# A change to a kernel

A Trainium2 kernel in Tile for eight cores. Each change is traced through the code before it is run; then its result is given, and at the end why.

## The inputs

From the reference program:

~~~python
D_MODEL = 2048
BATCH = 1
SEQ = 512
DEPTH = 1
GRID_W = 64
PLE_DIM = 256
HG_HEADS = 8
HG_DK = 128
HG_DV = 128
HG_W = HG_HEADS * HG_DK
HG_CHUNK = 64
NA_HEADS = 8
NA_HD = 128
NA_W = NA_HEADS * NA_HD
NA_KH = 8
NA_KW = 16
N_IN = 5 * HG_W + 4 * NA_W + 2 * D_MODEL
EPS = 1e-6
NEG = -1e30
F_MIN = 1e-6
kernel_name = "hybrid_hgrn2_natten_gated_encoder"
_SPLITS = [HG_W, 2 * HG_W, 3 * HG_W, 4 * HG_W, 5 * HG_W,
           5 * HG_W + NA_W, 5 * HG_W + 2 * NA_W, 5 * HG_W + 3 * NA_W,
           5 * HG_W + 4 * NA_W, 5 * HG_W + 4 * NA_W + D_MODEL]
_drawn_inputs = setup_float32
def setup_float32(seed: int = 0) -> dict:
    key = jax.random.key(0)
    ks = jax.random.split(key, 16)
    n = jax.random.normal
    f32 = jnp.float32
    return {
        "x": n(ks[0], (BATCH, SEQ, D_MODEL), f32),
        "p": n(ks[1], (DEPTH, BATCH, SEQ, PLE_DIM), f32),
        "norm_g": 1.0 + 0.02 * n(ks[2], (DEPTH, D_MODEL), f32),
        "w_in": n(ks[3], (DEPTH, D_MODEL, N_IN), f32) * D_MODEL ** -0.5,
        "hgrn_lb": n(ks[4], (DEPTH, 2, HG_W), f32),
        "hgrn_onorm": 1.0 + 0.02 * n(ks[5], (DEPTH, HG_DV), f32),
        "na_qnorm": 1.0 + 0.02 * n(ks[6], (DEPTH, NA_HD), f32),
        "na_knorm": 1.0 + 0.02 * n(ks[7], (DEPTH, NA_HD), f32),
        "na_rpb": 0.02 * n(ks[8], (DEPTH, NA_HEADS, 2 * NA_KH - 1, 2 * NA_KW - 1), f32),
        "w_branch_a": n(ks[9], (DEPTH, HG_W, D_MODEL), f32) * HG_W ** -0.5,
        "w_branch_b": n(ks[10], (DEPTH, NA_W, D_MODEL), f32) * NA_W ** -0.5,
        "w_out": n(ks[11], (DEPTH, D_MODEL, D_MODEL), f32) * D_MODEL ** -0.5,
        "ple_norm": 1.0 + 0.02 * n(ks[12], (DEPTH, D_MODEL), f32),
        "w_ple_gate": n(ks[13], (DEPTH, D_MODEL, D_MODEL), f32) * D_MODEL ** -0.5,
        "w_ple": n(ks[14], (DEPTH, PLE_DIM, D_MODEL), f32) * PLE_DIM ** -0.5,
    }
def setup_float32(seed=0):
    import zlib
    import numpy as np
    out = dict(_drawn_inputs(seed))
    spreads = {}
    factors = {'norm_g': 6.518,
     'hgrn_onorm': 24.705,
     'na_qnorm': 8.0,
     'na_knorm': 8.0,
     'na_rpb': 100.382,
     'ple_norm': 200.0,
     'w_ple_gate': 31.584,
     'p': 6.245,
     'w_ple': 6.248}
    for name, (base, spread) in spreads.items():
        noise = np.random.default_rng([zlib.crc32(name.encode()), seed]).standard_normal(out[name].shape)
        drawn = base * np.exp(spread * noise) if base else spread * noise
        out[name] = __import__('jax').numpy.asarray(drawn.astype(out[name].dtype))
    for name, factor in factors.items():
        out[name] = (out[name] * factor).astype(out[name].dtype)
    return out
def setup_inputs():
    return {k: jnp.asarray(v).astype(jnp.bfloat16) for k, v in setup_float32(0).items()}
~~~

## The kernel

This version passes the check below.

~~~python
import heapq
import itertools
import numpy as np
import ml_dtypes
import concourse.bass as bass
from concourse import mybir
from concourse.libnrt import PhysicalAddress
from concourse.replica_groups import get_dma_mask_from_physical, logical_to_physical_core_id
BF = mybir.dt.bfloat16
FH = mybir.dt.float16
F32 = mybir.dt.float32
U8 = mybir.dt.uint8
AF = mybir.ActivationFunctionType
ALU = mybir.AluOpType
AX = mybir.AxisListType
ET = mybir.EngineType
ORDERED = {ET.PE, ET.Activation, ET.Pool, ET.SP, ET.DVE}
EPS = 1e-6
FMIN = 1e-6
NEG = -1e30
ALL8 = ("core_a", "core_b", "hbm")
PSCALE = 64.0
SSCALE = 2.0 ** -16
MC = 6
def input_shard_spec():
    return {
        "na_rpb": (None, ALL8, None, None),
        "w_branch_a": (None, None, ALL8),
        "w_branch_b": (None, None, ALL8),
    }
def view(t, off, dims):
    a = t[:]
    return bass.AP(tensor=a.tensor, offset=a.offset + off, ap=[list(a.ap[0])] + [list(d) for d in dims])
def tables():
    s = np.arange(128)
    lv = np.zeros((128, 7, 128), np.uint8)
    for i in range(7):
        m = 1 << i
        lv[:, i, :] = ((s[:, None] // (2 * m)) == (s[None, :] // (2 * m))) & ((s[:, None] // m) != (s[None, :] // m))
    cm = np.zeros((128, 3, 32, 8), np.float32)
    for n, b in enumerate((0, 1, 3)):
        for q in range(128):
            c = 16 * b + q // 8
            c0 = min(max(c - 8, 0), 48)
            for j in range(32):
                cc = 16 * b - 8 + j
                if not (c0 <= cc < c0 + 16):
                    cm[q, n, j, :] = NEG
    return lv, cm.reshape(128, 768).astype(ml_dtypes.bfloat16)
def kernel(tc, ins, outs):
    nc = tc.nc
    out = outs[0]
    lvn, cmn = tables()
    lv_d = nc.inline_tensor(lvn.reshape(128, 896), name="lvmask")
    cm_d = nc.inline_tensor(cmn, name="colmask")
    w_in = ins["w_in"]
    with (
        tc.sbuf_pool(name="c", bufs=1) as cp,
        tc.sbuf_pool(name="wp", bufs=4) as wp,
        tc.sbuf_pool(name="wk", bufs=2) as wk,
        tc.psum_pool(name="mm", bufs=3) as pmm,
        tc.psum_pool(name="lv", bufs=2) as plv,
        tc.psum_pool(name="ax", bufs=3) as pax,
        tc.tile_pool(name="dr", bufs=1, space=bass.MemoryType.DRAM) as dr,
    ):
        OU = [cp.tile([128, 2, 8, 128], BF, name=f"OU{b}") for b in range(4)]
        SQ = [cp.tile([128, 8, 4], FH, name=f"SQ{h}") for h in range(2)]
        early = tc.sbuf_pool(name="early", bufs=1)
        ep = early.__enter__()
        with tc.manual_schedule(engines=ORDERED):
            prm = cp.tile([16, 128], BF, name="prm")
            prn = cp.tile([128, 5], BF, name="prn")
            nc.gpsimd.dma_start(out=prm[:], in_=ins["norm_g"][0].rearrange("(k p) -> k p", p=128))
            idb = cp.tile([16, 16], BF, name="idb")
            idh = cp.tile([128, 128], FH, name="idh")
            def identity(t, n):
                nc.gpsimd.memset(t[:], 0.0)
                nc.gpsimd.affine_select(out=t[:], in_=t[:], compare_op=ALU.not_equal, fill=1.0, base=0, pattern=[[-1, n]], channel_multiplier=1)
            identity(idb, 16)
            xT = ep.tile([128, 16, 512], BF, name="xT")
            def load_x(c):
                nc.sync.dma_start_transpose(out=xT[:, 2 * c:2 * c + 2, :], in_=ins["x"][0, :, c * 256:(c + 1) * 256])
            load_x(0)
            load_x(1)
            nc.scalar.preload_act_table_set("natural_log_exp_and_others")
            pid_of = {e: e.partition_id() for e in (nc.scalar, nc.gpsimd)}
            wma = wp.tile([128, 16, 256], BF, name="w_m0", tag="wm", bufs=3)
            wv = wp.tile([128, 16, 256], BF, name="wv", tag="wm", bufs=3)
            wmb = wp.tile([128, 16, 256], BF, name="w_m1", tag="wm", bufs=3)
            def load_m(eng, i, k0, k1):
                src = w_in[0, k0 * 128:k1 * 128, bass.ds(pid_of[eng] * 256 + 9216 + 2048 * i, 256)]
                eng.dma_start(out=(wma, wmb)[i][:, k0:k1, :], in_=src.rearrange("(k p) c -> p k c", p=128))
            load_m(nc.scalar, 0, 0, 2)
            load_m(nc.scalar, 0, 2, 4)
            load_m(nc.scalar, 0, 4, 6)
            load_m(nc.scalar, 0, 6, 8)
            load_x(2)
            pid = pid_of[nc.sync] = nc.sync.partition_id()
            def wcol(base, width=128):
                return w_in[0, :, bass.ds(pid * width + base, width)].rearrange("(k p) c -> p k c", p=128)
            wt = {nm: wp.tile([128, 16, 128], BF, name="w_" + nm, tag="w") for nm in ("hf", "hb")}
            def load_wk(nm, base, k0, k1):
                nc.sync.dma_start(out=wt[nm][:, k0:k1, :], in_=wcol(base)[:, k0:k1, :])
            for c in range(3, 8):
                load_x(c)
                if c > 3:
                    load_m(nc.sync, 0, 2 * c, 2 * c + 2)
                load_wk("hf", 2048, 2 * c - 6, 2 * c - 4)
            load_wk("hf", 2048, 10, 16)
            load_wk("hb", 3072, 0, 8)
            load_wk("hb", 3072, 8, 16)
            nhalf = cp.tile([128, 4], F32, name="nhalf")
            rp = cp.tile([1, 512], BF, name="rp")
            load_m(nc.gpsimd, 1, 0, 2)
            nc.gpsimd.memset(nhalf[:], -0.5)
            nc.gpsimd.memset(rp[:], 0.0)
            load_m(nc.gpsimd, 1, 2, 4)
            pace = ep.tile([1, 8], BF, name="pace")
            small = [
                (prn[:, 0:2], ins["ple_norm"][0].rearrange("(j c) -> c j", j=2)[bass.ds(pid_of[nc.gpsimd] * 128, 128), :]),
                (prn[:, 2:3], ins["hgrn_onorm"][0:1, :].rearrange("a c -> c a")),
                (prn[:, 3:4], ins["na_qnorm"][0:1, :].rearrange("a c -> c a")),
                (prn[:, 4:5], ins["na_knorm"][0:1, :].rearrange("a c -> c a")),
                (rp[0:1, 16:481], ins["na_rpb"][0].rearrange("h a b -> h (a b)")),
            ]
            for c in range(2, 8):
                nc.gpsimd.tensor_copy(pace[0:1, c:c + 1], xT[0:1, 2 * c - 2, 0:1])
                load_m(nc.gpsimd, 1, 2 * c, 2 * c + 2)
                if small:
                    dst, src = small.pop(0)
                    nc.gpsimd.dma_start(out=dst, in_=src)
            def load_w(nm, base):
                wt[nm] = wp.tile([128, 16, 128], BF, name="w_" + nm, tag="w")
                nc.sync.dma_start(out=wt[nm][:], in_=wcol(base))
            rpd = dr.tile([1, 512], BF, name="rpd")
            rr_ = wk.tile([1, 512], BF, name="rr_", tag="sq")
            nc.gpsimd.memset(rr_[:], 0.0)
            nc.gpsimd.tensor_copy(view(rr_, 16, [[31, 15], [1, 31]]), view(rp, 46, [[31, 15], [-1, 31]]))
            nc.sync.dma_start(out=rpd[:], in_=rr_[:])
            lvm = cp.tile([128, 7, 128], U8, name="lvm")
            cmk = cp.tile([128, 3, 32, 8], BF, name="cmk")
            load_w("hq", 0)
            load_w("nq", 5120)
            pT = cp.tile([128, 2, 512], BF, name="pT")
            xc = cp.tile([128, 2, 512], BF, name="xc")
            nc.sync.dma_start_transpose(out=pT[:], in_=ins["p"][0, 0])
            for j in range(2):
                nc.sync.dma_start_transpose(out=xc[:, j:j + 1, :], in_=ins["x"][0, :, bass.ds(pid * 128 + 1024 * j, 128)])
            load_w("nk", 6144)
            nc.sync.dma_start(out=wv[:, :, 0:128], in_=wcol(1024))
            nc.sync.dma_start(out=wv[:, :, 128:256], in_=wcol(7168))
            braw = cp.tile([128, 8, 32], BF, name="braw")
            ra = rpd[:]
            for r_ in range(8):
                nc.sync.dma_start(
                    out=braw[7 - r_:128:8, :, :],
                    in_=bass.AP(tensor=ra.tensor, offset=ra.offset + 8 + 31 * r_, ap=[[1, 16], [31, 8], [1, 32]]))
            identity(idh, 128)
            ones = cp.tile([128, 128], BF, name="ones")
            nc.gpsimd.memset(ones[:], 1.0)
            mean = cp.tile([128, 128], BF, name="mean")
            nc.gpsimd.memset(mean[:], 1.0 / 2048)
            epsb = cp.tile([128, 1], F32, name="epsb")
            nc.gpsimd.memset(epsb[:], EPS)
            qn = cp.tile([128, 512], FH, name="qn")
            kn = cp.tile([128, 640], FH, name="kn")
            nc.gpsimd.memset(kn[:, 0:64], 0.0)
            nc.gpsimd.memset(kn[:, 576:640], 0.0)
            vsh = cp.tile([128, 5, 128], FH, name="vsh")
            nc.gpsimd.memset(vsh[0:64, 0, :], 0.0)
            nc.gpsimd.memset(vsh[64:128, 4, :], 0.0)
            nc.gpsimd.dma_start(out=lvm[:].rearrange("p a b -> p (a b)"), in_=lv_d[:])
            nc.gpsimd.dma_start(out=cmk[:].rearrange("p a b c -> p (a b c)"), in_=cm_d[:])
            prt = cp.tile([128, 21], F32, name="prt")
            pg = cp.tile([128, 3], F32, name="pg")
            hT = [cp.tile([128, 512], FH, name=f"hT{k}") for k in range(16)]
            rsb = cp.tile([128, 512], FH, name="rsb")
            pp = pax.tile([128, 21], BF, name="pp", tag="ax")
            tz = pmm.tile([128, 128], BF, name="tz", tag="mm")
            ma_ps = [pmm.tile([128, 512], F32, name="ma_ps", tag="mm") for _ in range(2)]
            mb_ps = pax.tile([128, 512], F32, name="mb_ps", tag="ax")
            mc_ps = plv.tile([128, 512], F32, name="mc_ps", tag="lv")
            hf_ps = pax.tile([128, 512], F32, name="hf_ps", tag="ax")
            zz = ep.tile([128, 128], BF, name="zz")
            nc.vector.memset(zz[:], 0.0)
            Ft = cp.tile([128, 2, 512], F32, name="Ft")
            acc = ep.tile([128, 2, 512], BF, name="acc")
            def busy(n):
                for _ in range(n):
                    nc.tensor.transpose(tz[:], zz[:], zz[:])
            busy(28)
            nc.tensor.transpose(pp[:, 0:16], prm[:], idb[0:16, 0:16])
            busy(5)
            nc.vector.tensor_copy(prt[:, 0:16], pp[:, 0:16])
            sx = {}
            def add(c):
                nc.vector.tensor_tensor(out=acc[:], in0=acc[:], in1=sx[c][:], op=ALU.add)
            def behind(k):
                if k >= 2:
                    nc.tensor.matmul(mb_ps[:], wmb[:, k - 2, 0:128], hT[k - 2][:], start=k == 2, stop=k == 17)
                    if k - 2 < MC:
                        nc.tensor.matmul(mc_ps[:], wmb[:, k - 2, 128:256], hT[k - 2][:], start=k == 2, stop=k - 1 == MC)
                if k >= 6:
                    nc.tensor.matmul(hf_ps[:], wt["hf"][:, k - 6, :], hT[k - 6][:], start=k == 6, stop=False)
            for c in range(8):
                cs = slice(2 * c, 2 * c + 2)
                sx[c] = acc if c == 0 else wk.tile([128, 2, 512], BF, name="sx", tag="rstd")
                nc.scalar.activation(sx[c][:], xT[:, cs, :], AF.Square)
                for k in range(2 * c, 2 * c + 2):
                    nc.vector.tensor_scalar(out=hT[k][:], in0=xT[:, k, :], scalar1=prt[:, k:k + 1], scalar2=None, op0=ALU.mult)
                    for j in range(2):
                        nc.tensor.matmul(ma_ps[j][:], wma[:, k, j * 128:(j + 1) * 128], hT[k][:], start=k == 0, stop=k == 15)
                    behind(k)
                if c > 1:
                    add(c - 1)
            add(7)
            nc.vector.tensor_tensor(out=acc[:, 0, :], in0=acc[:, 0, :], in1=acc[:, 1, :], op=ALU.add)
            pr = pax.tile([128, 512], F32, name="pr", tag="ax")
            nc.tensor.matmul(pr[:], mean[:], acc[:, 0, :], start=True, stop=True)
            for k in (16, 17):
                behind(k)
            for k in range(12, 16):
                nc.tensor.matmul(hf_ps[:], wt["hf"][:, k, :], hT[k][:], start=False, stop=k == 15)
            lg = ep.tile([128, 512], F32, name="lg")
            nc.scalar.activation(lg[:], pr[:], AF.Ln, bias=epsb[:])
            nc.scalar.activation(rsb[:], lg[:], AF.Exp, scale=-0.5)
            nc.scalar.preload_act_table_set("sigmoid_and_others")
            early.__exit__(None, None, None)
            late = tc.sbuf_pool(name="late", bufs=1, reuse_waits="tile")
            lp = late.__enter__()
            clock = [0.0]
            pending = []
            serial = itertools.count()
            def at(delay, fn):
                heapq.heappush(pending, (clock[0] + delay, next(serial), fn))
            def tick(ns):
                clock[0] += ns
                while pending and pending[0][0] <= clock[0]:
                    heapq.heappop(pending)[2]()
            def drain():
                while pending:
                    t, _, fn = heapq.heappop(pending)
                    clock[0] = max(clock[0], t)
                    fn()
            def col_mm(w, c0=0, ks=range(16), ps=None):
                if ps is None:
                    ps = pmm.tile([128, 512], F32, name="ps", tag="mm")
                for n_, k in enumerate(ks):
                    nc.tensor.matmul(ps[:], w[:, k, c0:c0 + 128], hT[k][:], start=n_ == 0, stop=n_ == len(ks) - 1)
                    tick(263)
                return ps
            Kt = cp.tile([128, 2, 512], FH, name="Kt")
            Qt = cp.tile([128, 2, 512], FH, name="Qt")
            early_ks = (0, 1, 2, 3, 4, 5, 6, 7, 14, 15, 12, 8, 13, 9, 10, 11)
            def gate(d, z):
                z0, z = z, wk.tile([128, 512], F32, name="z", tag="rstd")
                nc.vector.tensor_tensor(out=z[:], in0=z0[:], in1=rsb[:], op=ALU.mult)
                nc.scalar.activation(Ft[:, d, :], z[:], AF.Sigmoid)
                nc.scalar.activation(Kt[:, d, :], z[:], AF.Sigmoid, scale=-1.0)
            def floor(d):
                nc.vector.tensor_scalar(out=Ft[:, d, :], in0=Ft[:, d, :], scalar1=FMIN, scalar2=None, op0=ALU.max)
            raw = list(hT)
            hS = [cp.tile([128, 512], FH, name=f"hS{n_}") for n_ in range(4)]
            for n_ in range(4):
                nc.gpsimd.tensor_tensor(out=hS[n_][:], in0=raw[early_ks[12 + n_]][:], in1=rsb[:], op=ALU.mult)
            def conv(n0, n1):
                for k in early_ks[n0:n1]:
                    nc.vector.tensor_tensor(out=hT[k][:], in0=hT[k][:], in1=rsb[:], op=ALU.mult)
            sm = [[lp.tile([128, 512], FH, name=f"sm{i}{j}") for j in range(2)] for i in range(2)]
            def gate_m(ps, dst):
                z = wk.tile([128, 512], F32, name="z", tag="rstd")
                nc.vector.tensor_tensor(out=z[:], in0=ps[:], in1=rsb[:], op=ALU.mult)
                nc.scalar.activation(dst[:], z[:], AF.Sigmoid)
            gate(0, hf_ps)
            gate_m(ma_ps[0], sm[0][0])
            floor(0)
            zb = col_mm(wt["hb"], ks=early_ks)
            conv(0, 6)
            gate_m(ma_ps[1], sm[0][1])
            conv(6, 9)
            gate(1, zb)
            conv(9, 12)
            floor(1)
            gate_m(mb_ps, sm[1][0])
            mc = lp.tile([128, 512], F32, name="mc")
            nc.vector.tensor_tensor(out=mc[:], in0=mc_ps[:], in1=rsb[:], op=ALU.mult)
            for n_ in range(4):
                hT[early_ks[12 + n_]] = hS[n_]
            ps = col_mm(wt["hq"], ks=early_ks)
            nc.gpsimd.memset(SQ[0][:], 0.0)
        OA = [cp.tile([128, 8, 256], FH, name=f"OA{h}") for h in range(2)]
        OB = [cp.tile([128, 8, 256], FH, name=f"OB{h}") for h in range(2)]
        YH = [[cp.tile([128, 8, 256], FH, name=f"YH{h}{j}") for j in range(2)] for h in range(2)]
        XH = [[cp.tile([128, 8, 256], FH, name=f"XH{h}{j}") for j in range(2)] for h in range(2)]
        bufs = OA + OB + YH[0] + YH[1] + XH[0] + XH[1] + SQ
        shared = [t[:] for t in bufs] + [t[:, :, 1:8, :] for t in OU]
        with (
            tc.collective(replica_groups=[list(range(8))], shared_outs=shared, sems=len(bufs)) as cc,
            tc.manual_schedule(engines=ORDERED),
        ):
            def gather(i, mine):
                inc = cc.remote_dma_broadcast_einops(bufs[i][:], mine[:], remote_sem=cc.sems[i], repeat="R p f -> S p R f")
                cc.wait_inc(cc.sems[i], inc, acquire=[bufs[i][:]])
            def to_first(b, split):
                dst = OU[b]
                rows = out[0, b * 128:(b + 1) * 128, :].rearrange("p (j x) -> p j x", j=2)
                got = cc.sems[(0, 1, 3, 5)[b]:]
                for arm in tc.SwitchCoreId([ET.Pool, ET.SP], n=512):
                    rank = arm.logical % 8
                    node = arm.node_id_4
                    first = logical_to_physical_core_id(arm.logical - rank, node)
                    if rank == 0:
                        cores = [logical_to_physical_core_id(arm.logical + r, node) for r in range(1, 8)]
                        inc = sum(bin(get_dma_mask_from_physical(c, first)).count("1") for c in cores)
                        for n_, js in enumerate((slice(0, 1), slice(1, 2)) if split else (slice(0, 2),)):
                            cc.wait_inc(got[n_], inc * (js.stop - js.start), acquire=[dst[:, js, 1:8, :]])
                            nc.sync.dma_start(out=rows[:, js, :], in_=dst[:, js].rearrange("p j r c -> p j (r c)"))
                    else:
                        pa = PhysicalAddress.from_phys(first, node_id=node)
                        mask = get_dma_mask_from_physical(arm.pa.phys, first)
                        for j in range(2):
                            cc.remote_dma(dst[:, j, rank, :], dst[:, j, 0, :], remote_sem=got[j if split else 0], pid=pa.pnc, routing_id=pa.rid,
                                          dma_engine_mask=mask, local_sem=cc.sems[7])
                        if b == 3:
                            cc.wait_inc(cc.sems[7], bin(mask).count("1") * 8, acquire_for_writing=[t[:, :, 0, :] for t in OU],
                                        block_collective=True)
            load_w("hg", 4096)
            kd = lp.tile([128, 512], FH, name="kd")
            Fm = {1: Ft}
            for i in range(1, 8):
                m = 1 << i
                n = 512 // m
                Fm[m] = cp.tile([128, 2, n], F32, name=f"F{m}")
                src = Fm[m // 2]
                nc.gpsimd.tensor_tensor(
                    out=Fm[m][:], in0=view(src, 0, [[2 * n, 2], [2, n]]), in1=view(src, 1, [[2 * n, 2], [2, n]]), op=ALU.mult)
                if i == 1:
                    nc.gpsimd.tensor_tensor(out=kd[:], in0=Kt[:, 0, :], in1=Kt[:, 1, :], op=ALU.add)
            bias = [cp.tile([128, 32, 8], BF, name=f"bias{i}") for i in range(3)]
            og = lp.tile([128, 512], F32, name="og")
            ea = lp.tile([128, 512], F32, name="ea")
            biq = [t[:, i * 256:(i + 1) * 256] for t in (og, ea) for i in range(2)]
            iq = cp.tile([128, 4], F32, name="iq")
            nrq = cp.tile([128, 4], F32, name="nrq")
            def add_bias(i):
                nc.gpsimd.tensor_tensor(out=bias[i][:], in0=view(braw, 31, [[-1, 32], [32, 8]]), in1=cmk[:, i, :, :], op=ALU.add)
            def scale_bias(i):
                for b in ((0,), (1, 2), (3,))[i]:
                    nc.scalar.mul(biq[b], bias[i][:].rearrange("p c r -> p (c r)"), iq[:, b:b + 1])
            load_w("ng", 8192)
            sq_ = lp.tile([128, 512], F32, name="sq_")
            nc.scalar.activation(sq_[:], ps[:], AF.Sigmoid)
            nc.scalar.preload_act_table_set("natural_log_exp_and_others")
            q0 = lp.tile([128, 512], FH, name="q0")
            nc.vector.tensor_tensor(out=q0[:], in0=ps[:], in1=sq_[:], op=ALU.mult)
            nc.vector.tensor_tensor(out=Qt[:, 1, :], in0=q0[:], in1=Ft[:, 0, :], op=ALU.mult)
            nc.vector.tensor_tensor(out=Qt[:, 0, :], in0=q0[:], in1=Ft[:, 1, :], op=ALU.mult)
            nc.vector.tensor_copy(prt[:, 16:21], prn[:])
            nc.vector.tensor_scalar(out=pg[:, 0:2], in0=prt[:, 16:18], scalar1=1.0 / PSCALE, scalar2=None, op0=ALU.mult)
            nc.vector.tensor_scalar(out=pg[:, 2:3], in0=prt[:, 19:20], scalar1=128.0 ** -0.5, scalar2=None, op0=ALU.mult)
            A = cp.tile([128, 4, 512], FH, name="A")
            def dblk():
                return view(A, 0, [[640, 4], [1, 128]])
            def diagonal():
                pd = plv.tile([128, 4, 128], F32, name="pd", tag="lv")
                for j in range(4):
                    sl = slice(j * 128, (j + 1) * 128)
                    nc.tensor.matmul(pd[:, j, :], kd[:, sl], q0[:, sl], start=True, stop=True)
                nc.vector.tensor_tensor(out=dblk(), in0=pd[:], in1=view(idh, 0, [[0, 4], [1, 128]]), op=ALU.mult)
                tick(300)
            def level(i):
                m = 1 << i
                nm_ = 512 // m
                if m <= 64:
                    pd = plv.tile([128, 4, 128], F32, name="pd", tag="lv")
                    for j in range(4):
                        for d in range(2):
                            o = m * (1 - d)
                            dims = [[2 * m, 64 // m], [1, m]]
                            nc.tensor.matmul(view(pd, 128 * j + o, dims), Kt[:, d, j * 128:(j + 1) * 128],
                                             view(Qt, 512 * (1 - d) + 128 * j + o, dims), start=True, stop=True)
                elif m == 128:
                    pd = plv.tile([128, 4, 128], F32, name="pd", tag="lv")
                    for n_, (s_, t_) in enumerate(((0, 1), (1, 0), (2, 3), (3, 2))):
                        d = 0 if s_ < t_ else 1
                        nc.tensor.matmul(pd[:, n_, :], Kt[:, d, s_ * 128:(s_ + 1) * 128],
                                         Qt[:, 1 - d, t_ * 128:(t_ + 1) * 128], start=True, stop=True)
                else:
                    for d in range(2):
                        pd = plv.tile([128, 2, 256], F32, name="pd2", tag="lv")
                        for s2 in range(2):
                            s_ = 2 * d + s2
                            t0 = 256 * (1 - d)
                            nc.tensor.matmul(pd[:, s2, :], Kt[:, d, s_ * 128:(s_ + 1) * 128],
                                             Qt[:, 1 - d, t0:t0 + 256], start=True, stop=True)
                        nc.scalar.copy(A[:, 2 * d:2 * d + 2, 256 * (1 - d):256 * (1 - d) + 256], pd[:])
                if m < 256:
                    F = Fm[m]
                    dq = [[2 * m, nm_ // 2], [1, m]]
                    db = [[2, nm_ // 2], [0, m]]
                    kf = view(Kt, 0, dq)
                    kb = view(Kt, 512 + m, dq)
                    qv = view(Qt, 0, [[512 + m, 2]] + dq)
                    nc.gpsimd.tensor_tensor(out=kf, in0=kf, in1=view(F, 1, db), op=ALU.mult)
                    nc.vector.tensor_tensor(out=qv, in0=qv, in1=view(F, nm_ + 1, [[-(nm_ + 1), 2]] + db), op=ALU.mult)
                    nc.vector.tensor_tensor(out=kb, in0=kb, in1=view(F, nm_, db), op=ALU.mult)
                if i in (2, 3, 4):
                    add_bias(i - 2)
                    at(1200, lambda: scale_bias(i - 2))
                if m <= 64:
                    nc.vector.copy_predicated(dblk(), view(lvm, 128 * i, [[0, 4], [1, 128]]), pd[:])
                elif m == 128:
                    nc.scalar.copy(view(A, 128, [[1280, 2], [384, 2], [1, 128]]),
                                   pd[:].rearrange("p (a b) t -> p a b t", a=2))
                clock[0] += 400
                if i < 8:
                    at(2000, lambda: level(i + 1))
                else:
                    at(1000, try_hg)
            st = {}
            def try_hg():
                if "V" in st:
                    hg_out()
                else:
                    at(500, try_hg)
            at(2900, diagonal)
            at(4400, lambda: level(0))
            def rstd(ps, then):
                sq = wk.tile([128, 512], BF, name="sq", tag="sq")
                nc.scalar.activation(sq[:], ps[:], AF.Square)
                def fin():
                    p2 = pax.tile([128, 512], F32, name="p2", tag="ax")
                    nc.tensor.matmul(p2[:], ones[:], sq[:], start=True, stop=True)
                    r = wk.tile([128, 512], F32, name="rstd", tag="rstd")
                    nc.scalar.activation(r[:], p2[:], AF.Ln, scale=1.0 / 128, bias=epsb[:])
                    nc.scalar.activation(r[:], r[:], AF.Exp, scale=-0.5)
                    tick(263)
                    at(1500, lambda: then(r))
                at(900, fin)
            def normed(ps, dst, gcol, then=None):
                def fin(r):
                    nc.vector.scalar_tensor_tensor(
                        out=dst.rearrange("p (c r) -> p c r", r=8), in0=ps[:].rearrange("p (r c) -> p c r", c=64), scalar=gcol,
                        in1=r[:].rearrange("p (r c) -> p c r", c=64), op0=ALU.mult, op1=ALU.mult)
                    if then:
                        at(2400, then)
                return fin
            P = cp.tile([128, 4, 256], FH, name="P")
            PT = cp.tile([128, 4, 2, 128], FH, name="PT")
            mx = cp.tile([128, 4], F32, name="mx")
            mn = cp.tile([128, 4], F32, name="mn")
            prq = cp.tile([128, 4], F32, name="prq")
            l_ = cp.tile([128, 4], F32, name="l_")
            rl = cp.tile([128, 4], F32, name="rl")
            def scores(pb):
                S = wk.tile([128, 2, 256], F32, name="S", tag="rstd")
                s_ps = pax.tile([128, 2, 256], F32, name="s_ps", tag="ax")
                for bb in range(2):
                    b = pb * 2 + bb
                    nc.tensor.matmul(s_ps[:, bb, :], qn[:, b * 128:(b + 1) * 128], kn[:, b * 128:b * 128 + 256], start=True, stop=True)
                tick(264)
                for bb in range(2):
                    b = pb * 2 + bb
                    nc.vector.tensor_tensor_reduce(
                        out=S[:, bb, :], in0=s_ps[:, bb, :], in1=biq[b],
                        scale=-1.0, scalar=3e38, op0=ALU.add, op1=ALU.min, accum_out=mx[:, b:b + 1])
                nc.vector.tensor_tensor(out=mn[:, 2 * pb:2 * pb + 2], in0=mx[:, 2 * pb:2 * pb + 2], in1=prq[:, 2 * pb:2 * pb + 2], op=ALU.mult)
                for bb in range(2):
                    b = pb * 2 + bb
                    nc.scalar.activation(P[:, b, :], S[:, bb, :], AF.Exp, scale=nrq[:, b:b + 1], bias=mn[:, b:b + 1], accum_out=l_[:, b:b + 1])
                at(4500 if pb else 2000, lambda: soft(pb))
                if pb == 0:
                    at(1500, lambda: scores(1))
            def soft(pb):
                nc.vector.reciprocal(rl[:, 2 * pb:2 * pb + 2], l_[:, 2 * pb:2 * pb + 2])
                for bb in range(2):
                    b = pb * 2 + bb
                    (nc.vector if pb else nc.gpsimd).tensor_scalar(out=P[:, b, :], in0=P[:, b, :], scalar1=rl[:, b:b + 1], scalar2=None, op0=ALU.mult)
                at(1500 if pb else 4400, lambda: p_t(pb))
            def p_t(pb):
                pt = pax.tile([128, 2, 2, 128], FH, name="pt", tag="ax")
                for bb in range(2):
                    for h in range(2):
                        nc.tensor.transpose(pt[:, bb, h, :], P[:, pb * 2 + bb, h * 128:(h + 1) * 128], idh[:])
                nc.scalar.copy(PT[:, 2 * pb:2 * pb + 2], pt[:])
                tick(264)
            def query(ps):
                sq = wk.tile([128, 512], BF, name="sq", tag="sq")
                nc.scalar.activation(sq[:].rearrange("p (c r) -> p r c", r=8), ps[:].rearrange("p (r c) -> p r c", c=64), AF.Square)
                nc.vector.tensor_scalar(out=qn[:].rearrange("p (c r) -> p c r", r=8), in0=ps[:].rearrange("p (r c) -> p c r", c=64),
                                        scalar1=pg[:, 2:3], scalar2=None, op0=ALU.mult)
                def fin():
                    p2 = pax.tile([128, 4], F32, name="p2", tag="ax")
                    for b in range(4):
                        nc.tensor.matmul(p2[:, b:b + 1], sq[:, b * 128:(b + 1) * 128], ones[:, 0:1], start=True, stop=True)
                    nc.scalar.activation(prq[:], p2[:], AF.Ln, scale=1.0 / 128, bias=epsb[:])
                    nc.scalar.activation(iq[:], prq[:], AF.Exp, scale=0.5)
                    nc.scalar.activation(prq[:], prq[:], AF.Exp, scale=-0.5)
                    nc.vector.tensor_scalar(out=nrq[:], in0=prq[:], scalar1=-1.0, scalar2=None, op0=ALU.mult)
                    tick(70)
                at(900, fin)
            for nm, dst, gcol, then in (("nq", qn[:], pg[:, 2:3], None), ("nk", kn[:, 64:576], prt[:, 20:21], lambda: scores(0))):
                ps = col_mm(wt[nm], ks=early_ks)
                if nm == "nq":
                    query(ps)
                else:
                    rstd(ps, normed(ps, dst, gcol, then))
                if nm == "nq":
                    wa = wp.tile([128, 8, 256], BF, name="wa", tag="w")
                    nc.sync.dma_start(out=wa[:], in_=ins["w_branch_a"][0].rearrange("(k p) c -> p k c", p=128))
                else:
                    wb = wp.tile([128, 8, 256], BF, name="wb", tag="w")
                    nc.sync.dma_start(out=wb[:], in_=ins["w_branch_b"][0].rearrange("(k p) c -> p k c", p=128))
            def load_halves(dst, src, js=(0, 1), eng=nc.sync):
                for j in js:
                    eng.dma_start(out=dst[:, :, j * 128:(j + 1) * 128],
                                  in_=src[0, :, bass.ds(pid_of[eng] * 128 + 1024 * j, 128)].rearrange("(k p) c -> p k c", p=128))
            wl = cp.tile([128, 2, 256], BF, name="wl")
            load_halves(wl, ins["w_ple"])
            wo = wp.tile([128, 16, 256], BF, name="wo", tag="wm", bufs=3)
            wg = wp.tile([128, 16, 256], BF, name="wg", tag="wm", bufs=3)
            load_halves(wo, ins["w_out"], (0,))
            V = cp.tile([128, 4, 128], FH, name="V")
            nvN = cp.tile([128, 4, 128], FH, name="nvN")
            vd = dr.tile([640, 128], FH, name="vd")
            va = vd[:]
            for jp in range(2):
                ps = pmm.tile([128, 2, 256], F32, name="psv", tag="mm")
                for jj in range(2):
                    j = jp * 2 + jj
                    for k in range(16):
                        nc.tensor.matmul(ps[:, jj, :], hT[k][:, j * 128:(j + 1) * 128], wv[:, k, :], start=k == 0, stop=k == 15)
                        tick(132)
                nc.scalar.copy(nvN[:, jp * 2:jp * 2 + 2, :], ps[:, :, 128:256])
                nc.scalar.copy(V[:, jp * 2:jp * 2 + 2, :], ps[:, :, 0:128])
                for rr in range(2):
                    nc.sync.dma_start(
                        out=bass.AP(tensor=va.tensor, offset=va.offset + (64 + 4 * jp + rr) * 128, ap=[[1024, 64], [256, 2], [1, 128]]),
                        in_=nvN[rr * 64:(rr + 1) * 64, 2 * jp:2 * jp + 2, :])
            load_halves(wo, ins["w_out"], (1,))
            nc.sync.dma_start(out=vsh[:, 1:4, :], in_=vd[128:512, :].rearrange("(j p) d -> p j d", p=128))
            nc.sync.dma_start(out=vsh[64:128, 0, :], in_=vd[64:128, :])
            nc.sync.dma_start(out=vsh[0:64, 4, :], in_=vd[512:576, :])
            load_halves(wg, ins["w_ple_gate"], (0,))
            obm = [cp.tile([128, 256], FH, name=f"obm{h}") for h in range(2)]
            oam = [cp.tile([128, 256], FH, name=f"oam{h}") for h in range(2)]
            obs = lp.tile([128, 512], F32, name="obs")
            def pv():
                obp = pax.tile([128, 512], F32, name="obp", tag="ax")
                for b in range(4):
                    for h in range(2):
                        nc.tensor.matmul(obp[:, b * 128:(b + 1) * 128], vsh[:, b + h, :], PT[:, b, h, :], start=h == 0, stop=h == 1)
                nc.vector.tensor_copy(obs[:], obp[:])
                st["obs"] = True
                tick(530)
            at(8000, pv)
            def hg_out():
                op = pax.tile([128, 512], F32, name="op", tag="ax")
                for s_ in range(4):
                    nc.tensor.matmul(op[:], V[:, s_, :], A[:, s_, :], start=s_ == 0, stop=s_ == 3)
                sq = wk.tile([128, 512], BF, name="sq", tag="sq")
                nc.scalar.activation(sq[:], op[:], AF.Square)
                nc.vector.tensor_scalar(out=og[:], in0=op[:], scalar1=prt[:, 18:19], scalar2=None, op0=ALU.mult)
                tick(1050)
                def norm():
                    p2 = pax.tile([128, 512], F32, name="p2", tag="ax")
                    nc.tensor.matmul(p2[:], ones[:], sq[:], start=True, stop=True)
                    r = wk.tile([128, 512], F32, name="rstd", tag="rstd")
                    nc.scalar.activation(r[:], p2[:], AF.Ln, scale=1.0 / 128, bias=epsb[:])
                    tick(263)
                    finish(r)
                def finish(r):
                    if "e" not in st:
                        at(300, lambda: finish(r))
                        return
                    g = st["e"]
                    nc.scalar.activation(g[:], g[:], AF.Ln)
                    nc.scalar.activation(g[:], g[:], AF.Exp, scale=-1.0)
                    nc.scalar.activation(r[:], r[:], AF.Exp, scale=-0.5)
                    nc.scalar.preload_act_table_set("sigmoid_and_others")
                    nc.vector.tensor_tensor(out=og[:], in0=st["psa"][:], in1=og[:], op=ALU.mult)
                    nc.vector.tensor_tensor(out=og[:], in0=og[:], in1=g[:], op=ALU.mult)
                    for h in range(2):
                        hs = slice(h * 256, (h + 1) * 256)
                        nc.vector.tensor_tensor(out=oam[h][:], in0=og[:, hs], in1=r[:, hs], op=ALU.mult)
                        gather(h, oam[h])
                at(900, norm)
            st["V"] = True
            psa = col_mm(wt["hg"])
            nc.scalar.activation(ea[:], psa[:], AF.Exp, scale=-1.0)
            nc.vector.tensor_scalar(out=ea[:], in0=ea[:], scalar1=1e30, scalar2=1.0, op0=ALU.min, op1=ALU.add)
            st["psa"], st["e"] = psa, ea
            sgb = wk.tile([128, 2, 256], F32, name="sg", tag="rstd")
            gb = lp.tile([128, 2, 256], F32, name="g_ng")
            for h in range(2):
                hs = slice(h * 256, (h + 1) * 256)
                psb = pmm.tile([128, 256], F32, name="psb", tag="mm")
                for k in range(16):
                    nc.tensor.matmul(psb[:], wt["ng"][:, k, :], hT[k][:, hs], start=k == 0, stop=k == 15)
                    tick(132)
                if h:
                    drain()
                nc.scalar.activation(sgb[:, h, :], psb[:], AF.Sigmoid)
                nc.vector.tensor_tensor(
                    out=gb[:, h, :].rearrange("p (r c) -> p r c", c=64), in0=obs[:].rearrange("p (c r) -> p r c", r=8)[:, 4 * h:4 * h + 4, :],
                    in1=psb[:].rearrange("p (r c) -> p r c", c=64), op=ALU.mult)
                nc.vector.tensor_tensor(out=obm[h][:], in0=sgb[:, h, :], in1=gb[:, h, :], op=ALU.mult)
                gather(2 + h, obm[h])
            load_halves(wg, ins["w_ple_gate"], (1,), nc.gpsimd)
            pw = lp.tile([128, 4, 256], FH, name="pw")
            def ple2(b2):
                ps = pax.tile([128, 2, 256], F32, name="pwp", tag="ax")
                for bb in range(2):
                    b = b2 * 2 + bb
                    for kk in range(2):
                        nc.tensor.matmul(ps[:, bb, :], pT[:, kk, b * 128:(b + 1) * 128], wl[:, kk, :], start=kk == 0, stop=kk == 1)
                nc.vector.tensor_copy(pw[:, b2 * 2:b2 * 2 + 2, :], ps[:])
            at(1000, lambda: ple2(0))
            at(2500, lambda: ple2(1))
            xg = lp.tile([128, 2, 512], FH, name="xg")
            for j in range(2):
                nc.gpsimd.tensor_scalar(out=xg[:, j, :], in0=xc[:, j, :], scalar1=pg[:, j:j + 1], scalar2=None, op0=ALU.mult)
            ps = col_mm(wmb, 128, range(MC, 16))
            nc.vector.tensor_tensor(out=mc[:], in0=ps[:], in1=mc[:], op=ALU.add)
            nc.scalar.activation(sm[1][1][:], mc[:], AF.Sigmoid)
            drain()
            for h in range(2):
                hs = slice(h * 256, (h + 1) * 256)
                tt = {}
                for i, (w, O) in enumerate(((wa, OA[h]), (wb, OB[h]))):
                    for j in range(2):
                        py = (pax, pmm)[i].tile([128, 256], F32, name="py", tag=("ax", "mm")[i])
                        for r_ in range(8):
                            nc.tensor.matmul(py[:], w[:, r_, j * 128:(j + 1) * 128], O[:, r_, :], start=r_ == 0, stop=r_ == 7)
                        t1 = wk.tile([128, 256], F32, name="t1", tag=f"t{i}")
                        nc.vector.tensor_tensor(out=t1[:], in0=py[:], in1=sm[i][j][:, hs], op=ALU.mult)
                        tt[i, j] = t1
                        if i:
                            ym = wk.tile([128, 256], FH, name="ym", tag="ym")
                            nc.vector.tensor_tensor(out=ym[:], in0=tt[0, j][:], in1=t1[:], op=ALU.add)
                            gather(4 + 2 * h + j, ym)
            KS = list(range(0, 16, 2)) + list(range(1, 16, 2))
            xt = [None, None]
            x2h = [wk.tile([128, 2, 256], FH, name="x2h", tag="x2h") for h in range(2)]
            sqx = [wk.tile([128, 2, 256], BF, name="sqx", tag="sqx") for h in range(2)]
            r2 = [wk.tile([128, 2], F32, name="r2", tag="r2") for h in range(2)]
            ss = [wk.tile([128, 2], F32, name="ss", tag="ss") for h in range(2)]
            def ssq_out(h):
                xt[h] = plv.tile([128, 2, 256], FH, name="xt", tag="lv")
                for tb in range(2):
                    for j in range(2):
                        nc.tensor.transpose(xt[h][:, tb, j * 128:(j + 1) * 128], x2h[h][:, j, tb * 128:(tb + 1) * 128], idh[:])
                for tb in range(2):
                    nc.scalar.activation(sqx[h][:, tb, :], xt[h][:, tb, :], AF.Square, accum_out=ss[h][:, tb:tb + 1])
            def ssq_send(h):
                sm_ = wk.tile([128, 4], FH, name="sm_", tag="sm_")
                nc.vector.tensor_scalar(out=sm_[:, 0:2], in0=ss[h][:], scalar1=SSCALE, scalar2=None, op0=ALU.mult)
                nc.vector.scalar_tensor_tensor(out=sm_[:, 2:4], in0=ss[h][:], scalar=SSCALE, in1=sm_[:, 0:2],
                                               op0=ALU.mult, op1=ALU.subtract)
                gather(12 + h, sm_)
            def rs2(h):
                s2 = wk.tile([128, 2], F32, name="s2", tag="s2")
                nc.vector.tensor_reduce(out=s2[:], in_=SQ[h][:].rearrange("p r (l t) -> p t r l", t=2), axis=AX.XY, op=ALU.add)
                nc.vector.tensor_scalar(out=s2[:], in0=s2[:], scalar1=1.0 / (2048 * PSCALE * PSCALE * SSCALE), scalar2=EPS / (PSCALE * PSCALE),
                                        op0=ALU.mult, op1=ALU.add)
                nc.gpsimd.tensor_tensor(out=r2[h][:], in0=s2[:], in1=nhalf[:, 0:2], op=ALU.pow)
            for h in range(2):
                for j in range(2):
                    cs = slice(j * 128, (j + 1) * 128)
                    px = pmm.tile([128, 256], F32, name="px", tag="mm")
                    for n_, k in enumerate(KS):
                        nc.tensor.matmul(px[:], wo[:, k, cs], YH[h][k % 2][:, k // 2, :], start=n_ == 0, stop=n_ == 15)
                        if n_ == 12 and h == 1 and j == 0:
                            ssq_out(0)
                    xm = wk.tile([128, 256], FH, name="xm", tag="xm")
                    hs = slice(h * 256, (h + 1) * 256)
                    nc.vector.scalar_tensor_tensor(out=xm[:], in0=px[:], scalar=pg[:, j:j + 1], in1=xg[:, j, hs], op0=ALU.mult, op1=ALU.add)
                    gather(8 + 2 * h + j, xm)
                    nc.vector.tensor_tensor(out=x2h[h][:, j, :], in0=px[:], in1=xc[:, j, hs], op=ALU.add)
                    if h == 1 and j == 0:
                        ssq_send(0)
            for h in range(2):
                for tb in range(2):
                    b = 2 * h + tb
                    for c0, w in (((0, 256),), ((0, 128), (128, 128)), ((0, 128), (128, 128)), ((0, 128), (128, 64), (192, 64)))[b]:
                        c1 = c0 + w
                        pz = pmm.tile([128, w], F32, name="pz", tag="mm")
                        for k in range(16):
                            nc.tensor.matmul(pz[:], XH[h][k // 8][:, k % 8, tb * 128:(tb + 1) * 128], wg[:, k, c0:c1], start=k == 0, stop=k == 15)
                            if k == 8 and b == 0:
                                rs2(0)
                            if k == 10 and b == 0:
                                ssq_out(1)
                            if k == 8 and b == 1 and c0 == 0:
                                rs2(1)
                        if b == 0:
                            ssq_send(1)
                        gz = wk.tile([128, w], FH, name="gz", tag="gz")
                        nc.scalar.activation(gz[:], pz[:], AF.Sigmoid, scale=r2[h][:, tb:tb + 1])
                        t3 = wk.tile([128, w], FH, name="t3", tag="t3")
                        nc.vector.tensor_tensor(out=t3[:], in0=gz[:], in1=pw[:, b, c0:c1], op=ALU.mult)
                        if w == 256:
                            nc.vector.tensor_tensor(out=OU[b][:, :, 0, :], in0=t3[:].rearrange("p (j c) -> p j c", c=128),
                                                    in1=xt[h][:, tb, :].rearrange("p (j c) -> p j c", c=128), op=ALU.add)
                        else:
                            nc.vector.tensor_tensor(out=OU[b][:, c0 // 128, 0, c0 % 128:c0 % 128 + w], in0=t3[:], in1=xt[h][:, tb, c0:c1], op=ALU.add)
                    to_first(b, b >= 1)
        late.__exit__(None, None, None)
~~~

## The check

Each version is built for the chip and then run in the instruction-level simulator with its race detector on. The run must end, and the outputs must be finite and agree with the reference within bounds. A version can fail by a data race, a semaphore race, a deadlock, NaN or inf, wrong values, a read of memory that it has not written, or a refusal by the build. The simulator fills memory that was never written with NaN and refuses most reads of bytes that still belong to an earlier tile. Tile gives a tile its slot at its first write; tiles of one tag take their slots in the order in which the code first writes them, while other ready work may be reordered; a deadlock over slots is found when the kernel is built.

## Change 1, to the kernel above

~~~diff
--- before.py
+++ after.py
@@ -553,7 +553,7 @@
                 nc.vector.tensor_copy(obs[:], obp[:])
                 st["obs"] = True
                 tick(530)
-            at(8000, pv)
+            at(8400, pv)
             def hg_out():
                 op = pax.tile([128, 512], F32, name="op", tag="ax")
                 for s_ in range(4):
~~~

### Trace

1. The diff has one hunk. `at(8000, pv)` becomes `at(8400, pv)`. It alters only the host-side trace time at which `pv` emits its code: 8 matmuls into `obp` (pool tag "ax", one 2 KiB bank), the copy to `obs`, and `tick(530)`. No shape, semaphore count or tag changes.

2. Question: is `obs` still written before it is read? The reader is the `gb` line, `in0=obs[:]...`, in the `ng` loop. `if h: drain()` does not cover h=0, so `pv` must fire within the ticks that precede. Since `engines=ORDERED` covers every engine, emission order is queue order, and the virtual clock must be run by hand.

3. Clock up to the V loop:
 - The hb and hq passes cost 16 x 263 each, giving 8416. `diagonal` is due at 11316 and `level(0)` at 12816.
 - nq pass: the 12th tick is 11572, where `diagonal` runs, to 11872. The 16th is 12924, where level 0 runs, to 13324. Level 1 is due at 15324 and the query `fin` at 14224.
 - nk pass: `fin` runs at 14376, to 14446. Level 1 runs at 15498, to 15898, with level 2 due at 17898. The 16th tick is 18002, where level 2 runs, to 18402. The key `fin` is due at 19302.

4. V loop, 64 ticks of 132:
 - Tick 7 is 19326. `scale_bias(0)` and the key `fin` run, to 19589.
 - Tick 14 is 20513. Level 3 runs, to 20913.
 - Tick 16 is 21177. `normed` runs, and `scores(0)` is due at 23577.
 - Tick 30 is 23025. Level 4 runs, to 23425.
 - Tick 32 is 23689. `scores(0)` runs, to 23953.
 - Tick 44 is 25537. Level 5 runs, to 25937; then `scores(1)`, to 26201, with `soft(0)` nested. `p_t(0)` is due at 30601 and `soft(1)` at 30701.
 - Tick 58 is 28049. Level 6 runs, to 28449, with level 7 due at 30449.
 - Tick 64 is 29241.
 So `pv` was due at 37241 and is now due at 37641.

5. hg pass from 29241:
 - Tick 5 is 30556. Level 7 runs, to 30956; then `p_t(0)`, to 31220, with `soft(1)` nested. `p_t(1)` is due at 32720.
 - Tick 11 is 32798. `p_t(1)` runs, to 33062, and level 8 nested, to 33462. `try_hg` is due at 34462.
 - Tick 15 is 34514. `hg_out` runs, to 35564, with `norm` due at 36464.
 - Tick 16 is 35827. Then `st["e"]` is set.

6. ng with h=0, ticks of 132:
 - Tick 5 is 36487. `norm` runs, to 36750, and `finish` finds "e" at once.
 - Formerly `pv` ran at tick 9 (37278). Now tick 11 is 37542 and tick 12 is 37674, the first at or above 37641. `pv` runs there, to 38204.
 - Four ticks remain, ending at 38732. The old path gives 37808 + 7 x 132 = 38732 as well.
 The copy into `obs` is therefore emitted ahead of the h=0 `gb` line, with four matmuls to spare, so the read-before-write suspicion has no path. The latest workable tick is the 16th, at 36750 + 11 x 132 = 38202, about 560 above the new due time.

7. Do the inputs of `pv` still precede it? `PT` for both halves comes from `p_t(0)` and `p_t(1)`, at 30601 and 32720, far earlier. `vsh` is filled by memsets and the three DMAs emitted before `at(...)`. Both hold.

8. Could the "ax" order or a slot wait change? The order is `pt`(0), `pt`(1), `op`, `p2`, `obp` in both versions. With three slots, `obp` follows `pt`(1), whose only reader is `nc.scalar.copy(PT[:, 2 * pb:2 * pb + 2], pt[:])`, emitted well before and not dependent on the open `psb` group. No cycle forms.

9. `obp` matmuls now sit after the 12th instead of the 9th matmul of `psb`. `psb` is under tag "mm", another bank. The Trainium skill's PSUM page says a `first_mm` clear touches only the bank of its output, so the open accumulation keeps its bits.

10. Vector order: the `obs` copy follows the `finish` operations in both versions, since no other callback lies between 37241 and 37674. The h=0 group ends at the same 38732 in both versions, so the later `ple2` times and everything downstream are emitted identically.

11. Weighing: the riskiest access is the h=0 read of `obs`. It is closed by `tick(132)` reaching 37674 at the 12th k, ahead of that line. Only three PE matmuls move ahead of the `pv` block. The forecast is a pass.

Verdict before the run: it passes the check (chance of passing: 96 in 100).

### Result

The version passed the check.

## Why change 1 passed

A near version read memory that it had not written, or went out of bounds:

~~~text
concourse.bass_interp.WorkerFailure: Worker process crashed during simulation: 1 (exit code 1), 2 (exit code 1), 3 (exit code 1), 4 (exit code 1), 5 (exit code 1), 6 (exit code 1), 7 (exit code 1), 8 (exit code 1)
Worker 1 raised RuntimeError: Attempt to read data for sbuf tensor obs_847 (id: 141) accessed memory that's potentially conflicting with
- xT_134 (line 80, id: 16)
(The other workers' errors are in this exception's `raised`, and on stderr.)
~~~

From that version to this one:

~~~diff
--- before.py
+++ after.py
@@ -554,5 +554,5 @@
                 st["obs"] = True
                 tick(530)
-            at(9000, pv)
+            at(8400, pv)
             def hg_out():
                 op = pax.tile([128, 512], F32, name="op", tag="ax")
~~~

With every engine in `ORDERED`, emission order is queue order. `pv` must therefore be emitted before the h=0 line that reads `in0=obs[:]`. The `if h: drain()` comes only at h=1, so the h=0 group depends on its `tick(132)` calls alone.

After the V loop the clock stands at 29241, so `at(8400, pv)` is due at 37641. The hg pass and `norm` bring the clock to 36750 at the fifth h=0 tick. The twelfth tick reads 36750 + 7 x 132 = 37674, so `pv` runs there and writes `obs` with four matmuls of that group left. Without `pv`, the sixteenth tick would read 38202.

The near version's `at(9000, pv)` is due at 38241, 39 after that last tick. Its `pv` first fires within h=1, after the h=0 `gb` line has already read `obs`. Its message fits: the read of `obs_847` meets `xT_134`. `obs` comes from the `late` pool, opened after `early`, which held `xT`, was closed; with no write yet, those bytes still belonged to `xT`.

The deciding rule, that callbacks emit when the virtual clock reaches them, is in the code. That a read may not touch an earlier tile's bytes is in the message.

The trace in hindsight. The forecast was right. Step 6 decided it: `pv` at the twelfth h=0 tick, 37674, ahead of the `gb` read. The recount of steps 3 to 6 agrees throughout: 8416, 18402, 29241, 35827, 36750, 37674 and 38732. The margin of "about 560" in step 6 is 561, and the near version, due 600 later, falls just outside it, as that count predicts. The slot order of step 8 also recounts: `obp` follows `pt`(1) by three tiles. The pass settles the slot and read-order doubts of steps 6 and 8 for the simulator; no chip run is shown.

To carry over. When a delay on a trace-time callback changes, run the virtual clock to the last tick before the first reader of what the callback writes, and check whether a `drain()` covers that reader or only a later one.
